# A change to a kernel

A Trainium2 kernel in raw Bass. Each change is traced through the code before it is run; then its result is given, and at the end why.

## The inputs

From the reference program:

~~~python
D_MODEL = 1024
BATCH = 1
SEQ = 512
DEPTH = 1
NSA_HEADS = 8
NSA_KV_GROUPS = 2
NSA_HPG = NSA_HEADS // NSA_KV_GROUPS
NSA_HEAD_DIM = 64
CMP_BLOCK = 32
CMP_STRIDE = 16
CMP_HIDDEN = 256
SLC_BLOCK = 64
SLC_COUNT = 16
WINDOW = 512
Q_BLOCK = 128
ROPE_THETA = 500000.0
ROPE_DIM = NSA_HEAD_DIM // 4
RET_HEADS = 4
RET_HEAD_DIM = 128
RET_CHUNK = 128
RET_ROT_BASE = 10000.0
MLP_HIDDEN = 4 * D_MODEL
NORM_EPS = 1e-6
NEG = -1e30
BIG = 1e30
NSA_Q_W = NSA_HEADS * NSA_HEAD_DIM
NSA_KV_W = NSA_KV_GROUPS * NSA_HEAD_DIM
RET_W = RET_HEADS * RET_HEAD_DIM
IN_SIZES = (NSA_Q_W, NSA_KV_W, NSA_KV_W, NSA_KV_W, NSA_KV_W, NSA_KV_W, NSA_KV_W, 3 * NSA_HEADS,
            RET_W, RET_W, RET_W, RET_W, D_MODEL, D_MODEL)
IN_WIDTH = sum(IN_SIZES)
CHUNK = 64
HEAD_DIM = 64
FOX_HEADS = 8
DSA_HEADS = 8
IDX_HEADS = 8
IDX_DIM = 32
TOPK_MAX = 256
ROPE_FRACTION = 4
D_FF = 2816
N_SUBLAYERS = 3
FOX_WIDTH = FOX_HEADS * HEAD_DIM
DSA_WIDTH = DSA_HEADS * HEAD_DIM
D_IN = sum(IN_SIZES_2)
def setup_inputs(seed=0):
    out = dict(first_inputs(seed))
    for name, value in second_inputs(seed + 1).items():
        if name != "x":
            out[name + "_2"] = value
    return out
def setup_inputs(seed=0):
    import zlib
    import numpy as np
    out = dict(_drawn_inputs(seed))
    spreads = {}
    factors = {'norm_mix': 3.777,
     'cmp_pos_k': 8.0,
     'cmp_pos_v': 3.876,
     'norm_mlp': 3.072,
     'norm_final': 2.802,
     'ada_b_2': 3.493,
     'norm_g_2': 4.241,
     'fox_f_bias_2': 64.0,
     'fox_qk_g_2': 8.0,
     'dsa_qk_g_2': 8.0}
    for name, (base, spread) in spreads.items():
        noise = np.random.default_rng([zlib.crc32(name.encode()), seed]).standard_normal(out[name].shape)
        drawn = base * np.exp(spread * noise) if base else spread * noise
        out[name] = jnp.asarray(drawn.astype(out[name].dtype))
    for name, factor in factors.items():
        out[name] = (out[name] * factor).astype(out[name].dtype)
    return out
~~~

## The kernel

This version passes the check below. Parts that the changes do not touch are left out, as marked.

~~~python
import math
from contextlib import ExitStack
import numpy as np
import concourse.bass as bass
from concourse import mybir
F32 = mybir.dt.float32
F32R = mybir.dt.float32r
I32 = mybir.dt.int32
ALU = mybir.AluOpType
ACT = mybir.ActivationFunctionType
AX = mybir.AxisListType.X
P = 128
S = 512
NT = S // P
D = 1024
KD = D // P
# ... lines 17 to 39 left out
def weight_stream():
    at, n = {}, 0
    for name, count in (("nsa", 10), ("rq", 4), ("cmpk", 4), ("rk", 4), ("cmpv", 4), ("rvg", 8), ("mixb1", 12), ("mixa1", 12), ("out1", 8),
                        ("up0", 16), ("down0", 16), ("up1", 16), ("down1", 16),
                        ("f1up0", 24), ("f1down0", 12), ("f1up1", 20), ("f1down1", 10),
                        ("fox", 8), ("dsa", 11), ("mixa2", 12), ("mixb2", 12), ("out2", 8),
# ... lines 46 to 49 left out
AT, N_SLABS = weight_stream()
def proj_blocks():
    rope = lambda t, i, trig, perm, scale=1.0: ("rope", t, i, trig, perm, scale)
# ... lines 53 to 89 left out
def mix_kernel(nc, T, out):
    with ExitStack() as ctx:
# ... lines 92 to 102 left out
        KB = 1024
# ... lines 104 to 109 left out
        R = used[0]
# ... lines 111 to 114 left out
        t4 = lambda name, at, n=4, dt=F32: sb(name, [P, n, S], dt, R + at * KB)
        rqT, rkT, qT, srg, kvT, rv = (t4(n, a) for n, a in (("rqT", 0), ("rkT", 8), ("qT", 16), ("srg", 24),
                                                         ("kvT", 32), ("rv", 44)))
        vrow = sb("vrow", [P, NT, 256], F32, R + 40 * KB)
        dmat = t4("dmat", 52)
# ... lines 120 to 126 left out
        blklo = sb("blklo", [P, CMP_S, 62], F32R, R + 56 * KB)
        partb = sb("partb", [P, KD, S], F32, R + 44 * KB)
        mixlo1 = sb("mixlo1", [P, KD, S], F32R, R + 44 * KB)
        mixhi1 = sb("mixhi1", [P, KD, S], F32R, R)
        gsig = t4("gsig", 32, 2)
        O1 = {"a": (t4("nsahi", 16, 4, F32R), t4("nsalo", 24, 4, F32R)),
              "b": (t4("rethi", 0, 4, F32R), t4("retlo", 8, 4, F32R))}
        fqT, fkT, dqT, fv = (t4(n, a) for n, a in (("fqT", 0), ("fkT", 8), ("dqT", 16), ("fv", 32)))
        rel = [t4("rel0", 24, 2), t4("rel1", 28, 2)]
# ... lines 136 to 142 stand in the diff
        score = t4("score", 60, 2)
        rowS = sb("rowS", [P, NT, 48], F32, R + 43 * KB)
        FThl = sb("FThl", [P, S], F32R, R + 44 * KB)
        FT = selx[0:8, 2, :]
        part2 = [t4("part2a", 32), t4("part2b", 44)]
        part2 = [part2[k // 4][:, k % 4, :] for k in range(KD)]
        mixlo2 = [t4("mixlo2a", 32, 4, F32R), t4("mixlo2b", 44, 4, F32R)]
        mixlo2 = [mixlo2[k // 4][:, k % 4, :] for k in range(KD)]
        mixhi2 = sb("mixhi2", [P, KD, S], F32R, R)
        O2 = {"a": (t4("foxhi", 0, 4, F32R), t4("foxlo", 8, 4, F32R)),
              "b": (t4("dsahi", 16, 4, F32R), t4("dsalo", 24, 4, F32R))}
# ... lines 154 to 177 left out
        late_a, late_b, late_c = t4("late_a", 24), t4("late_b", 48), t4("late_c", 56)
# ... lines 179 to 181 left out
        gsig2 = sb("gsig2", [P, 2, S], F32, used[0])
# ... lines 183 to 192 left out
        ps = ctx.enter_context(nc.psum_tensor("ps", [P, 8, S], F32))
# ... lines 194 to 202 left out
        w_used = sem("w_used")
# ... lines 204 to 230 left out
        ix_mm, ix_relu, ix_acc = sem("ix_mm"), sem("ix_relu"), sem("ix_acc")
# ... lines 232 to 275 left out
        mm = 0
        for name, blocks in BL.items():
            g, s = G0[name], AT[name]
            for b in blocks:
                s += {"A": 2, "B": 2, "K": 1, "G": 0}[b[0]]
                for x in range(n_out[b[0]]):
                    if b[0] != "G" and x == {"A": 3, "B": 1, "K": 3}[b[0]]:
                        OUT_DONE[g] = (w_used, s)
# ... lines 284 to 297 left out
        for d, name in enumerate(X_BEFORE_DOWN):
            for m in range(KD):
                DOWN_DONE[name, m] = (dn_done, 7 * d + m + 1) if m < KD - 1 else (w_used, AT[name] + DOWN_K[name])
        def one_done(done, name, n, c, slab):
            return (done, n + (5 if name[-1] == "2" else 1)) if c == 0 else (w_used, AT[name] + 3 * n + slab)
        UNITS1 = [(i, cc, b) for i in range(NT) for cc in range(2) for b in range(3)]
        BLOCKS1 = [1 if b == 0 else i + 1 for i, cc, b in UNITS1]
        TURNS1 = [sum(BLOCKS1[:u]) for u in range(len(UNITS1) + 1)]
        WIDTH1 = [N_CMP if b == 0 else (i + 1) * P for i, cc, b in UNITS1]
        UNITS2 = [("fox", i, cc) for i in reversed(range(NT)) for cc in range(2)]
# ... lines 308 to 328 stand in the diff
        MOD_END = [(46, 48), (50, 54), (56, 60), (62, 66), (68, 72), (0, 0)]
        UNITS = [(1, (2 * a, 2 * a + 1, 2 * a + 4, 2 * a + 5)) for a in range(2)]
        UNITS += [(i, range(2 * a, 2 * a + 2)) for i in (2, 3) for a in range(4)]
        SUMS = [0]
        for i, hs in UNITS:
            SUMS.append(SUMS[-1] + len(hs))
        ONES = col(C_AV + 1)
        def by_group(t, slot, c):
# ... lines 337 to 341 left out
        def _(sp):
# ... lines 343 to 368 left out
            def load_projection(name, w, start=0, end=N_SLABS):
                s = AT[name]
                for b in BL[name]:
# ... lines 372 to 376 left out
                    elif b[0] == "K":
# ... lines 378 to 393 left out
            def load_up(name, c0, ws):
# ... lines 395 to 398 left out
                step = 256 * (2 if len(ws) == 1 else 1)
                assert len(body) == 4
                with sp.Fori(0, n) as i:
                    for j, (w, q, b) in enumerate(body):
                        sp.wait_ge(w_split, i * 4 + (s0 + j - SLOTS + 1))
                        v = w[4 * q * P:4 * (q + 1) * P, :].rearrange("(k p) n -> p k n", p=P)
                        for a in (0, 64):
                            sp.dma_start(raw[a:a + 64, (s0 + j) % SLOTS, :].rearrange("p (k n) -> p k n", k=4),
                                         v[a:a + 64, :, bass.ds(i * step + (c0 + 256 * b), 256)])\
# ... lines 408 to 413 left out
                v = w.rearrange("(s p) n -> p s n", p=P)
                for q in range(4):
                    load_next(AT[name] + q, v[:, 4 * q:4 * q + 4, :])
            load_projection("rq", w_in)
            load_cmp("cmpk", T["cmp_k_w1"][0])
            load_projection("rk", w_in)
            load_cmp("cmpv", T["cmp_v_w1"][0])
            load_projection("rvg", w_in)
# ... lines 422 to 428 stand in the diff
                for n in range(4):
                    for q in range(2):
                        load_next(s, cols(w, 4 * q, gate + 256 * n, P))
                        s += 1
                    if heads_apart:
                        sp.wait_ge(w_split, s - SLOTS + 1)
                        for g in range(2):
                            sp.dma_start(
# ... lines 437 to 442 left out
            load_branch("mixb1", w_in, W1["gb"], T["w_proj_b"][0], False)
# ... lines 444 to 455 left out
            load_branch("mixa2", w_in_2, W2["ga"], T["w_br_fox_2"][0], False)
# ... lines 457 to 464 left out
        def _(pool):
            def low(s, i=None):
# ... lines 467 to 471 left out
                for lo, src, hi in parts:
                    last = pool.tensor_tensor(lo, src, hi.bitcast(F32), ALU.subtract)
# ... lines 474 to 493 left out
            lows(SLOTS, AT["mixb1"] + SLOTS)
            retention()
            lows(AT["mixb1"] + SLOTS, N_SLABS)
        @block.tensor
        def _(pe):
            after_compress = {"rk": 1, "rvg": 2}
            def three(out_, lhi, llo, rhi, rlo, first, last):
                pe.matmul(out_, lhi, rhi, start=first, stop=False)
                pe.matmul(out_, lhi, rlo, start=False, stop=False)
                return pe.matmul(out_, llo, rhi, start=False, stop=last)
# ... lines 504 to 529 left out
            def idle(n, count):
# ... lines 531 to 533 left out
                hi, _ = slab(s, 8)
                for _ in range(count):
                    pe.matmul(ps[:, 1, :], hi[:, 0, :], whi[:, s % SLOTS, 0:S], start=True, stop=True)
# ... lines 537 to 552 left out
            def projection(name, hn):
# ... lines 554 to 564 left out
                for n in range(len(blocks) + 2):
                    if n < len(blocks):
                        b = blocks[n]
                        if b[0] == "B":
                            banks = [bank(g + c) for c in range(2)]
                            for q in range(2):
                                pe.wait_ge(w_split, s + 1)
                                hi, lo = slab(s)
                                for x in range(8):
# ... lines 574 to 578 left out
                                    mm = three(ps[:, banks[c], :], hi[:, k, cc], lo[:, k, cc], hhi[:, kk, :], hlo[:, kk, :],
# ... lines 580 to 582 left out
                                mm.then_inc(w_used, 1)
# ... lines 584 to 588 left out
                        elif b[0] == "A":
                            banks = [bank(g + t) for t in range(NT)]
                            for q in range(2):
                                pe.wait_ge(w_split, s + 1)
                                hi, lo = slab(s)
                                for t in range(NT):
                                    tt = slice(t * P, t * P + P)
                                    for k in range(4):
                                        kk = 4 * q + k
                                        mm = three(ps[:, banks[t], 0:256], hhi[:, kk, tt], hlo[:, kk, tt], hi[:, k, :],
                                                   lo[:, k, :], kk == 0, kk == 7)
                                    if q == 1 and t < NT - 1:
                                        mm.then_inc(pj_mm, 1)
                                mm.then_inc(w_used, 1)
                                s += 1
                            g += NT
                        elif b[0] == "G":
                            pe.wait_ge(wsm_ready, b[3])
                            w, bk = b[1], bank(g)
                            for k in range(KD):
                                mm = three(ps[0:w, bk, :], wsmhi[:, k, 0:w], wsmlo[:, k, 0:w], hhi[:, k, :], hlo[:, k, :],
# ... lines 610 to 618 left out
                        else:
                            pe.wait_ge(w_split, s + 1)
                            hi, lo = slab(s, KD)
                            for t in range(NT):
                                tt = slice(t * P, t * P + P)
                                bk = bank(g)
                                for k in range(KD):
                                    mm = three(ps[:, bk, 0:P], hhi[:, k, tt], hlo[:, k, tt], hi[:, k, :], lo[:, k, :],
# ... lines 627 to 630 left out
                            mm.then_inc(w_used, 1)
# ... lines 632 to 682 left out
            def compress_hidden(kv):
# ... lines 684 to 686 left out
                for q in range(4):
                    s = AT[name] + q
                    pe.wait_ge(w_split, s + 1)
                    hi, lo = slab(s)
                    for k in range(4):
                        kk = 4 * q + k
                        mm = three(ps[0:62, 0, 0:256], blkhi[:, kk, :], blklo[:, kk, :], hi[:, k, :], lo[:, k, :],
                                   kk == 0, kk == CMP_S - 1)
                    mm.then_inc(w_used, 1)
# ... lines 696 to 723 left out
                mm.then_inc(mod_turned, 1)
            def index_unit(u):
                i, heads = UNITS[u]
                if u >= 1:
                    pe.wait_ge(ix_relu, u)
                n = (i + 1) * P
                for a, h in enumerate(heads):
                    rs = slice(32 * (h % 4), 32 * (h % 4) + 32)
                    mm = pe.matmul(ps[:, 6 + a % 2, a // 2 * n:a // 2 * n + n], iqT[rs, h // 4, i * P:(i + 1) * P],
# ... lines 733 to 758 stand in the diff
                        mm.then_inc(w_used, 1)
                    elif step > 0:
                        mm.then_inc((mb_g, mb_p)[step - 1], 1)
            def nsa_attention():
                def score_pair(u, p):
                    i, cc, b = UNITS1[u]
                    n, x = WIDTH1[u], 4 * u + 2 * p
                    if x >= 2:
                        pe.wait_ge(at_exp["nsa"], x - 1)
# ... lines 768 to 798 left out
                def branch_b(d, k0, k1):
                    branch("mixb1", d, k0, k1, O1["b"], (rt_done, 4))
                n = len(UNITS1)
                for r in range(n + 2):
# ... lines 803 to 805 left out
                    done = 0
                    for j in range(nb + 1):
                        if j == (nb + 1) // 2 and r < n:
                            branch_b(r, done, max(2, done))
                            done = max(2, done)
# ... lines 811 to 815 left out
                        if r < n and done < 4:
                            branch_b(r, done, done + 1)
                            done += 1
                        if j >= 1:
                            values(r - 2, j - 1)
                    if r < n:
                        branch_b(r, done, 4)
            def mix_last(name, outs, outs_ready):
                s = AT[name]
                b4, b8 = (4, 8) if name[-1] == "2" else (0, 0)
                for n in range(4):
                    for c in range(2):
                        pe.wait_ge(*((ma_sig, b8 + 2 * (n - 1) + c + 1) if n else (mb_m, b8 + 6 + c + 1)))
                    for q in range(2):
                        pe.wait_ge(w_split, s + 1)
                        hi, lo = slab(s)
                        for c in range(2):
                            for k in range(4):
                                kk = 4 * q + k
                                mm = three(ps[:, 6 + c, :], hi[:, k, P * c:P * c + P], lo[:, k, P * c:P * c + P],
# ... lines 836 to 838 left out
                        mm.then_inc(w_used, 1)
                        s += 1
                    pe.wait_ge(w_split, s + 1)
                    hi, lo = slab(s)
                    ohi, olo = outs
                    if n == 0:
                        pe.wait_ge(*outs_ready)
                    for c in range(2):
                        if n >= 1:
                            pe.wait_ge(ma_m, b8 + 2 * (n - 1) + c + 1)
                        for k in range(4):
                            mm = three(ps[:, c, :], hi[:, k, P * c:P * c + P], lo[:, k, P * c:P * c + P],
# ... lines 851 to 853 left out
                    mm.then_inc(w_used, 1)
# ... lines 855 to 860 left out
            def fd_attention():
# ... lines 862 to 876 left out
                        pe.wait_ge(f_ready, 1)
                    for g in range(2):
                        h = 2 * c + g
                        pe.matmul(ps[:, (x + g) % 3, 0:n], selr[:, h:h + 1].broadcast_to([P, P]), FThl[:, 0:n], start=False,
                                  stop=True).then_inc(at_qk["fd"], 1)
                def turn(u, j):
                    t = TURNS2[u] + j
                    if j == 0:
# ... lines 885 to 890 stand in the diff
                                              P3[u % 3][:, 2 * p + g, j * P:j * P + P], ident)
                    mm.then_inc(at_tr["fd"], 1)
                def values(u, j):
                    kind, i, cc = UNITS2[u]
                    t = TURNS2[u] + j
                    if u % 2 == 0 and u > 0 and j == 0:
                        pe.wait_ge(at_done["fd"], u // 2)
                    pe.wait_ge(at_pt["fd"], t + 1)
# ... lines 899 to 911 left out
                def filler(r, a, b):
                    for q in range(4 * FILL2[r] + a, 4 * FILL2[r] + b):
                        branch("mixa2", q // 4, q % 4, q % 4 + 1, O2["a"], (at_done["fd"], NT))
                n = len(UNITS2)
                for r in range(n + 2):
                    nb = BLOCKS2[r - 2] if r >= 2 else 0
                    quarters = 4 * (FILL2[r + 1] - FILL2[r])
                    if 2 * r < len(UNITS):
# ... lines 920 to 931 stand in the diff
                        if j >= 1:
                            values(r - 2, j - 1)
            def down(name, ahi, alo, ready, ready0, banks_free):
                K, s0 = DOWN_K[name], AT[name]
                def one(k, i=None, j=0):
                    if i is None:
                        s = s0 + k
                        pe.wait_ge(w_split, s + 1)
# ... lines 940 to 946 left out
                    hi, lo = slab(s, KD)
                    for m in range(KD):
                        if k == 0:
                            banks_free(m)
                        mm = three(ps[:, m, :], hi[:, m, :], lo[:, m, :], rhi, rlo, k == 0, False)
                    mm.then_inc(w_used, 1)
# ... lines 953 to 969 left out
                for m in range(KD):
                    for k in last:
                        hi, lo = slab(s0 + k, KD)
                        mm = three(ps[:, m, :], hi[:, m, :], lo[:, m, :], ahi[:, k, :],
# ... lines 974 to 976 left out
                mm.then_inc(w_used, tail)
            def up(h):
                s0, u0 = AT[f"up{h}"], 16 * h
                def blocks(i, first=False, before=()):
                    for b in range(2):
                        for q in range(2):
                            j = 2 * b + q
                            if j in before:
                                before[j]()
                            pe.wait_ge(w_split, i * 4 + (s0 + j + 1))
                            hi, lo = slab(s0 + j)
                            for x in range(8):
# ... lines 989 to 999 left out
                                mm = three(ps[:, ch, :], hi[:, k, P * c:P * c + P], lo[:, k, P * c:P * c + P],
# ... lines 1001 to 1003 left out
                            mm.then_inc(w_used, 1)
# ... lines 1005 to 1009 left out
            def ffn_up(f, h, hn):
# ... lines 1011 to 1013 left out
                def blocks(i, first=False, before=()):
                    for w, done, free in ((0, ff_g, ff_m1), (1, ff_u, ff_m2)):
                        for q in range(2):
                            j = 2 * w + q
                            if j in before:
                                before[j]()
                            pe.wait_ge(w_split, i * 4 + (s0 + j + 1))
                            hi, lo = slab(s0 + j)
                            for x in range(8):
# ... lines 1023 to 1033 left out
                                mm = three(ps[:, 2 * w + c, :], hi[:, k, P * c:P * c + P], lo[:, k, P * c:P * c + P],
                                           hhi[:, kk, :], hlo[:, kk, :], kk == 0, kk == 7)
                                if kk == 7 and c == 0:
                                    mm.then_inc(done, 1)
                            mm.then_inc(w_used, 1)
# ... lines 1039 to 1048 left out
            def ffn(f, hn):
                for h in range(2):
# ... lines 1051 to 1053 left out
                    def free(m):
                        if m < 4:
                            pe.wait_ge((ff_m1, ff_m2)[m // 2], u1)
                        elif f == 0 and h == 0:
# ... lines 1058 to 1060 left out
                        elif h == 1:
# ... lines 1062 to 1115 left out
        def _(sc):
            def high(s, i=None, per=SLOTS):
# ... lines 1118 to 1120 left out
                if i is None:
                    sc.wait_ge(w_landed[slot], 32 * (s // SLOTS + 1))
                    if s >= SLOTS:
                        sc.wait_ge(w_used, s - SLOTS + 1)
                else:
                    sc.wait_ge(w_landed[slot], i * 32 + 32 * (s // SLOTS + 1))
                    sc.wait_ge(w_used, i * SLOTS + (s - SLOTS + 1))
# ... lines 1128 to 1140 left out
            def norm(n, late=()):
                if n == 0:
# ... lines 1143 to 1151 left out
                    sc.activation(root[:, 0, :], early[:, 1:1 + NT], ACT.Sqrt, bias=col(C_EPS), scale=1.0 / D).then_inc(n_root, 1)
# ... lines 1153 to 1164 left out
                else:
                    e = STAT[n]
                    sc.activation(early[:, n + 2:n + 3], col(C_EPS), ACT.Sqrt)
                    for m in range(KD):
                        sc.wait_ge(x_ready, X_BEFORE_NORM[n] + m + 1)
                        sc.activation(SQUARES[m], xT[:, m, :], ACT.Square, scale=gtil[:, m:m + 1] if n == 3 else 1.0)\
# ... lines 1171 to 1186 left out
            def plain_highs(n, late):
                for m in range(KD):
                    sc.wait_ge(x_ready, X_BEFORE_NORM[n] + m + 1)
                    sc.activation(hhi[:, m, :], xT[:, m, :], ACT.Identity, scale=GAIN[n][:, m:m + 1]).then_inc(n_hi, 1)
# ... lines 1191 to 1195 left out
            def projection(name, hooks={}):
# ... lines 1197 to 1200 left out
                for n in range(len(BL[name]) + 2):
                    if n in hooks:
                        hooks[n]()
                    if n < len(BL[name]):
# ... lines 1205 to 1216 left out
                        for c in (b[4] if b[0] in "BK" else ()):
# ... lines 1218 to 1221 left out
                            elif c[0] == "silu":
# ... lines 1223 to 1227 left out
                            else:
                                if SLOT_FREE[name, v]:
                                    sc.wait_ge(pj_dve, SLOT_FREE[name, v])
                                scale = c[5] if c[0] == "rope" else 1.0
                                a = sc.activation(st[:, v % 4, :], o, ACT.Copy, scale=scale)
# ... lines 1233 to 1282 left out
            def nsa_attention():
                def exponentials(u, p):
                    for g in range(2):
# ... lines 1286 to 1290 left out
                        sc.activation(P3[u % 3][:, h, 0:WIDTH1[u]], ps[:, x % 3, 0:WIDTH1[u]], ACT.Exp, scale=-1.0,
# ... lines 1292 to 1305 left out
                for r in range(n + 2):
# ... lines 1307 to 1311 left out
                    for j in range(nb):
                        if j == (nb + 1) // 2 and r < n:
                            exponentials(r, 1)
                        copy_turned(r - 2, j)
                    if r < n and nb < 2:
                        exponentials(r, 1)
                    for h in {1: (0,), 2: (1,), 3: (2, 3)}.get(r, ()):
                        retention_high(h)
# ... lines 1320 to 1326 stand in the diff
                                sc.wait_ge(mb_m, (1 if m == 2 else 5) + c)
                            sc.activation(branch_gate("mixb1", m, c), ps[:, 6 + c, :], ACT.Tanh, scale=0.5).then_inc(mb_sig, 1)
                outputs(3)
            def mix_last(name, hi):
                b8 = 8 if name[-1] == "2" else 0
                for n in range(4):
                    for c in range(2):
                        sc.wait_ge(*one_done(ma_g, name, n, c, 2))
# ... lines 1335 to 1339 left out
                    for c in range(2):
                        sc.wait_ge(ma_t, b8 + 2 * n + c + 1)
                        sc.activation(hi[:, 2 * n + c, :], tmp[:, c, :], ACT.Copy).then_inc(ma_hi, 1)
            def fd_attention():
                def exponentials(u, p):
                    n = BLOCKS2[u] * P
                    for g in range(2):
# ... lines 1347 to 1351 left out
                        sc.activation(P3[u % 3][:, h, 0:n], ps[:, x % 3, 0:n], ACT.Exp, scale=-1.0,
# ... lines 1353 to 1360 left out
                    i = 3 - o if o < 4 else o - 4
                    sc.wait_ge(at_pv["fd"], TURNS2[2 * o + 2])
                    sc.activation(O2["ab"[o // 4]][0][:, :, i * P:(i + 1) * P], ps[:, 5, :].rearrange("p (c n) -> p c n", c=4),
                                  ACT.Copy).then_inc(at_hi["fd"], 1)
                def index_relu(u):
                    i, heads = UNITS[u]
                    w = (i + 1) * P * len(heads) // 2
                    sc.wait_ge(ix_mm, u + 1)
# ... lines 1369 to 1387 stand in the diff
                        index_relu(2 * r)
                    if r < n:
                        exponentials(r, 0)
                    for j in range(nb + 1):
                        if j == (nb + 1) // 2:
                            if 2 * r + 1 < len(UNITS):
# ... lines 1394 to 1402 stand in the diff
                sc.wait_ge(pj_ev, GEND["fox"])
                sc.activation(z, narrowT[0:8, :], ACT.Identity, bias=foxb[:, 0:1]).then_inc(f_z, 1)
                sc.wait_ge(f_e, 1)
                sc.activation(e, e, ACT.Exp, scale=-1.0).then_inc(f_l, 1)
                sc.wait_ge(f_e, 2)
                sc.activation(e, e, ACT.Ln).then_inc(f_l, 1)
            def forget_keys():
                sc.wait_ge(f_copied, 1)
                sc.activation(FThl[:, :], ps[:, 5, :], ACT.Copy).then_inc(f_hi, 1)
            def up(h):
                u0 = 16 * h
                counts, unit = ((MOD_UP0, ADA_SLOTS), (MOD_UP1, 24 + ADA_SLOTS))[h]
                for n in range(16):
                    if n % 2 == 0:
                        sc.wait_ge(up_mm, 8 * h + n // 2 + 1)
                    else:
                        sc.wait_ge(w_used, AT[f"up{h}"] + n + 1)
# ... lines 1420 to 1439 left out
            def ffn_up(f, h):
                u0 = 22 * f + 12 * h
                def chunks(i, units=(0, 0)):
                    at = lambda c, k: i * 2 + (u0 + c + k)
                    for c in range(2):
                        if c == 0:
                            sc.wait_ge(ff_g, i + (11 * f + 6 * h + 1))
                        else:
                            sc.wait_ge(w_used, i * 4 + (AT[f"f{f + 1}up{h}"] + 2))
                        sc.activation(st[:, c, :], ps[:, c, :], ACT.Sigmoid).then_inc(ff_sig, 1)
                    load_modulation(*units)
# ... lines 1451 to 1461 left out
                if f == 0 and h == 0:
                    for i in range(6):
                        ahead = lambda units: (min(units[0] + ADA_SLOTS, 72), min(units[1] + ADA_SLOTS, 72)) if units[1] else units
# ... lines 1465 to 1467 left out
                        elif i == 3:
                            sc.wait_ge(lt_sum, 2)
                            sc.activation(root[:, 2, :], ps[:, 6, 0:NT], ACT.Sqrt, bias=col(C_EPS)).then_inc(lt_root, 1)
                        elif i == 5:
# ... lines 1472 to 1478 left out
            def small_weights(count, parts):
                for lo, src in parts:
                    sc.dma_start(wsm[:, :, lo:lo + src.shape[2]], src).then_inc(ld_wsm, 16)
# ... lines 1482 to 1519 left out
            def compress_sigmoids(kv):
# ... lines 1521 to 1523 left out
                sc.wait_ge(w_used, AT[name] + 4)
# ... lines 1525 to 1579 left out
        def _(v_):
# ... lines 1581 to 1723 left out
            def compress_blocks(kv):
                ve.wait_ge(cm_shift, 64 * (kv + 1))
                if kv == 1:
                    ve.wait_ge(w_used, AT["cmpk"] + 4)
                pe_col = V2_PEK if kv == 0 else V2_PEV
                for g in range(2):
                    v = kshift[:, g, :].rearrange("p (c t) -> p t c", t=16)
                    for a in range(2):
                        last = ve.tensor_tensor(
# ... lines 1733 to 1748 left out
            def nsa_attention():
# ... lines 1750 to 1767 left out
                    link(ve.tensor_tensor(q22, q22, gate, ALU.mult))
                    for h in range(4):
                        w = P3[u % 3][:, h, 0:WIDTH1[u]]
                        ins = ve.tensor_scalar(w, w, q[:, h:h + 1], None, ALU.mult)
                    ins.then_inc(at_nrm["nsa"], 1)
                def outputs(i):
                    ve.wait_ge(at_hi["nsa"], i + 1)
                    hi, lo = (t[:, :, i * P:(i + 1) * P] for t in O1["a"])
# ... lines 1776 to 1782 stand in the diff
                    ve.wait_ge(mb_sig, 2 * n + c + 1)
                    ve.scalar_tensor_tensor(out=partb[:, 2 * n + c, :], in0=branch_gate("mixb1", n, c), scalar=1.0, in1=ps[:, 6 + c, :],
                                            op0=ALU.add, op1=ALU.mult).then_inc(mb_m, 1)
                ve.wait_ge(masks_ready, 1)
                ve.wait_ge(pj_ev, GEND["nsa"])
                first = gates[:, 0, :].rearrange("p (h b) -> p h b", b=3)[:, :, 0]
                link(ve.tensor_scalar(first, first, col(C_AV), None, ALU.mult))
                n = len(UNITS1)
# ... lines 1791 to 1803 left out
            def mix_last(name, part, hi, lo):
                b8 = 8 if name[-1] == "2" else 0
                for n in range(4):
# ... lines 1807 to 1816 left out
                    for c in range(2):
                        ve.wait_ge(ma_hi, b8 + 2 * n + c + 1)
                        ve.tensor_tensor(lo[2 * n + c], tmp[:, c, :], hi[:, 2 * n + c, :].bitcast(F32),
                                         ALU.subtract).then_inc(mx_ready, 1)
            def fd_attention():
# ... lines 1822 to 1837 left out
                    ve.wait_ge(at_exp["fd"], 4 * u + 4)
                    link(ve.reciprocal(q, ssum[:, u % 4, :]))
                    for h in range(4):
                        w = P3[u % 3][:, h, 0:BLOCKS2[u] * P]
                        ins = ve.tensor_scalar(w, w, q[:, h:h + 1], None, ALU.mult)
                    ins.then_inc(at_nrm["fd"], 1)
                def outputs(o):
                    i = 3 - o if o < 4 else o - 4
                    ve.wait_ge(at_hi["fd"], o + 1)
# ... lines 1847 to 1858 stand in the diff
                for r in range(n + 2):
                    if r >= 4 and r % 2 == 0:
                        outputs(r // 2 - 2)
                    half = (SELECTED[r] + SELECTED[r + 1]) // 2
                    if r < n:
# ... lines 1864 to 1869 stand in the diff
                        select(x)
                    if r < n:
# ... lines 1872 to 1880 stand in the diff
                link(ve.tensor_copy(twice[:, :], cst[0:8, C_ID:C_ID + P]))
                ve.tensor_copy(twice[:, 32:40], cst[0:8, C_ID:C_ID + 8])
                ve.wait_ge(f_z, 1)
                ve.scalar_tensor_tensor(out=e, in0=z, scalar=-1.0, in1=z, op0=ALU.mult, op1=ALU.max).then_inc(f_e, 1)
                ve.tensor_scalar(mn, z, 0.0, None, ALU.min)
                ve.wait_ge(f_l, 1)
                ve.tensor_scalar(e, e, 1.0, None, ALU.add).then_inc(f_e, 1)
                ve.wait_ge(f_l, 2)
                ve.tensor_tensor_scan(FT, mn, e, 0.0, ALU.add, ALU.subtract).then_inc(f_scan, 1)
# ... lines 1890 to 1899 left out
            def index_sums(u):
                i, heads = UNITS[u]
                n = (i + 1) * P
                w = score_of(i)
                ve.wait_ge(ix_relu, u + 1)
# ... lines 1905 to 1912 left out
            def select(x):
                i, step = x // N_SELECT + 1, x % N_SELECT
                w = score_of(i)
                if step == 0:
# ... lines 1917 to 1919 left out
                elif step == N_SELECT - 1:
                    ve.tensor_scalar(sel[:, i, 0:(i + 1) * P], w, (NEG + TAKEN) / 2, NEG, ALU.is_gt, ALU.mult)\
                      .then_inc(ix_sel, 1)
                elif step % 2:
# ... lines 1924 to 1926 left out
            def down(name, scale=None, n=None):
                for m in range(KD):
# ... lines 1929 to 1934 left out
                    if scale is None:
                        ve.tensor_tensor(xT[:, m, :], xT[:, m, :], ps[:, m, :], ALU.add).then_inc(x_ready, 1)
                    else:
                        ve.scalar_tensor_tensor(out=xT[:, m, :], in0=ps[:, m, :], scalar=scale[:, m:m + 1], in1=xT[:, m, :],
# ... lines 1939 to 1941 left out
                    elif n in STAT and 2 <= m <= 6:
# ... lines 1943 to 1998 left out
            def ffn_up(f, h):
                u0 = 22 * f + 12 * h
                def chunks(i, first=False, middle=lambda: None):
# ... lines 2002 to 2006 left out
                    for c in range(2):
                        if c == 0:
                            ve.wait_ge(ff_u, i + (11 * f + 6 * h + 1))
                        else:
                            ve.wait_ge(w_used, i * 4 + (AT[f"f{f + 1}up{h}"] + 4))
# ... lines 2012 to 2041 left out
            def ffn(f, scale):
                for h in range(2):
# ... lines 2044 to 2047 left out
                    down(f"f{f + 1}down{h}", scale, 4 if f == 0 and h == 1 else None)
# ... lines 2049 to 2093 left out
            mix_last("mixb2", part2, mixhi2, mixlo2)
# ... lines 2095 to 2097 left out
def constants():
# ... lines 2099 to 2104 left out
    for at, width, rot in ((C_PN, 64, 16), (C_PR, 128, 128), (C_PI, 32, 8)):
        half = rot // 2
        for m in range(P):
# ... lines 2108 to 2110 left out
            elif d < rot:
# ... lines 2112 to 2155 left out
~~~

## The check

Each version is built for the chip and then run in the instruction-level simulator with its race detector on. The run must end, and the outputs must be finite and agree with the reference within bounds. A version can fail by a data race, a semaphore race, a deadlock, NaN or inf, wrong values, a read of memory that it has not written, or a refusal by the build. The simulator fills memory that was never written with NaN and refuses most reads of bytes that still belong to an earlier tile.

## Change 1, to the kernel above

~~~diff
--- before.py
+++ after.py
@@ -136,7 +136,6 @@
         dkT = t4("dkT", 40, 1)
         dvrow = sb("dvrow", [P, NT, 64], F32, R + 42 * KB)
         iqT = t4("iqT", 46, 2)
-        gsig3 = t4("gsig3", 46, 2)
         ikT = t4("ikT", 50, 1)
         sel = t4("sel", 52, 4, F32R)
         selx = t4("selx", 52)
@@ -308,21 +307,27 @@
         UNITS2 += [("dsa", i, cc) for i in range(NT) for cc in range(2)]
         BLOCKS2 = [i + 1 for _, i, _ in UNITS2]
         TURNS2 = [sum(BLOCKS2[:u]) for u in range(len(UNITS2) + 1)]
-        FILL2 = [0] * 6 + [1, 2, 3, 4, 6, 8, 10, 13, 16, 19, 22, 24, 24]
+        FILL2 = [0, 2, 4, 4, 4, 4, 6, 8, 10, 12, 14, 16, 17, 19, 20, 21, 22, 23, 24]
         N_SELECT = 2 + 2 * (TOPK // 8)
-        SELECTED = [0, 0, 4, 12, 20, 27, 34, 40, 46, 57, 68, 78, 88, 96, 102, 102, 102, 102, 102]
+        SELECTED = [0, 0, 0, 4, 8, 10, 23, 36, 49, 59, 70, 79, 87, 95, 102, 102, 102, 102, 102]
         at_qk, at_max, at_exp, at_nrm, at_tr, at_pt, at_pv, at_hi, at_done = (
             {ph: sem(f"{ph}_{w}") for ph in ("nsa", "fd")} for w in ("qk", "max", "exp", "nrm", "tr", "pt", "pv", "hi", "done"))
         mb_g, mb_p, mb_sig, mb_m = (sem(n) for n in ("mb_g", "mb_p", "mb_sig", "mb_m"))
         ma_g, ma_p, ma_sig, ma_m, ma_t, ma_hi = (sem(n) for n in ("ma_g", "ma_p", "ma_sig", "ma_m", "ma_t", "ma_hi"))
         masks_ready = sem("masks_ready")
-        BRANCH = [(0, 0), (0, 1), (1, 0), (1, 1), (0, 2), (1, 2), (2, 0), (2, 1), (2, 2), (3, 0), (3, 1), (3, 2)]
+        BLOCK_ORDER = {"mixb1": (0, 1, 2, 3), "mixa2": (0, 3, 2, 1)}
+        BRANCH = {"mixb1": [(0, 0), (0, 1), (1, 0), (1, 1), (0, 2), (1, 2), (2, 0), (2, 1), (2, 2), (3, 0), (3, 1), (3, 2)],
+                  "mixa2": [(n, q) for n in BLOCK_ORDER["mixa2"] for q in (0, 1)] + [(n, 2) for n in BLOCK_ORDER["mixa2"]]}
         def branch_done(done, name, n, c, step):
-            return (done, n + (5 if name[-1] == "2" else 1)) if c == 0 else (w_used, AT[name] + BRANCH.index((n, step)) + 1)
+            if c == 0:
+                return done, BLOCK_ORDER[name].index(n) + (5 if name[-1] == "2" else 1)
+            return w_used, AT[name] + BRANCH[name].index((n, step)) + 1
+        def branch_bank(name, n, c, step):
+            return 3 + c if name == "mixa2" and n == 0 and step < 2 else 6 + c
         def branch_gate(name, n, c):
             if name == "mixb1":
                 return (gsig2 if n == 1 else gsig)[:, c, :]
-            return (gsig3 if n == 1 else gsig2)[:, c, :]
+            return gsig2[:, c, :] if n == 0 else part2[2 * n + c]
         MOD_UP0 = [1] * 8 + [0] * 8
         MOD_UP1 = [0] * 4 + [1] * 8 + [0] * 4
         MOD_MID = [(0, 0), (48, 50), (54, 56), (60, 62), (66, 68), (0, 0)]
@@ -422,7 +427,7 @@
             def load_branch(name, w, gate, wp, heads_apart):
                 s = AT[name]
                 if name in ("mixb1", "mixa2"):
-                    for n, step in BRANCH:
+                    for n, step in BRANCH[name]:
                         load_next(s, cols(w, 4 * step, gate + 256 * n, P) if step < 2 else cols(wp, 0, 256 * n, P))
                         s += 1
                     return
@@ -733,26 +738,34 @@
                                    ikT[rs, 0, 0:n], start=True, stop=True)
                 mm.then_inc(ix_mm, 1)
             def branch(name, d, k0, k1, outs, outs_ready):
-                (n, step), c = BRANCH[d // 2], d % 2
-                s, before = AT[name] + d // 2, 8 if name[-1] == "2" else 0
+                (n, step), c = BRANCH[name][d // 2], d % 2
+                s, before, x = AT[name] + d // 2, 8 if name[-1] == "2" else 0, BLOCK_ORDER[name].index(n)
                 if k0 == 0:
                     if c == 0:
                         pe.wait_ge(w_split, s + 1)
-                    if d < 2 and name == "mixa2":
-                        pe.wait_ge(ix_relu, len(UNITS))
+                    if name == "mixa2":
+                        if step == 0 and x == 1:
+                            pe.wait_ge(ix_relu, len(UNITS))
+                        elif step == 0 and x > 1:
+                            pe.wait_ge(mb_sig, before + 2 * (x - 1) + c + 1)
+                        elif step == 2 and x == 0:
+                            pe.wait_ge(mb_sig, before + 6 + c + 1)
+                            pe.wait_ge(*outs_ready)
+                        elif step == 2:
+                            pe.wait_ge(mb_m, before + 2 * (x - 1) + c + 1)
                     elif (n, step) in ((1, 0), (0, 2)):
                         pe.wait_ge(mb_sig, before + (1 if step == 0 else 3) + c)
                     elif step == 0 and n >= 2 or (n, step) == (1, 2):
                         pe.wait_ge(mb_m, before + 2 * (n - 1) + c + 1)
                     elif step == 2:
                         pe.wait_ge(mb_sig, before + 2 * n + c + 1)
-                    if (n, step) == (0, 2):
+                    if name == "mixb1" and (n, step) == (0, 2):
                         pe.wait_ge(*outs_ready)
                 hi, lo = slab(s)
                 rhi, rlo = (hhi, hlo) if step < 2 else outs
                 for k in range(k0, k1):
                     kk = 4 * step + k if step < 2 else k
-                    mm = three(ps[:, 6 + c, :], hi[:, k, P * c:P * c + P], lo[:, k, P * c:P * c + P],
+                    mm = three(ps[:, branch_bank(name, n, c, step), :], hi[:, k, P * c:P * c + P], lo[:, k, P * c:P * c + P],
                                rhi[:, kk, :], rlo[:, kk, :], kk == 0, kk == (7 if step < 2 else 3))
                 if k1 == 4 and k1 > k0:
                     if c == 1:
@@ -885,6 +898,8 @@
                         pe.wait_ge(at_nrm["fd"], u + 1)
                     if t >= 2:
                         pe.wait_ge(at_pt["fd"], t - 1)
+                    else:
+                        pe.wait_ge(mb_sig, 8 + t + 1)
                     for p in range(2):
                         for g in range(2):
                             mm = pe.transpose(ps[:, 3 + t % 2, (2 * g + p) * P:(2 * g + p + 1) * P],
@@ -920,12 +935,17 @@
                         index_unit(2 * r)
                     if r < n:
                         score_pair(r, 0)
+                    if r < 2:
+                        filler(r, 0, quarters // 2)
                     for j in range(nb + 1):
                         if j == (nb + 1) // 2:
                             if 2 * r + 1 < len(UNITS):
                                 index_unit(2 * r + 1)
                             if r < n:
                                 score_pair(r, 1)
+                        if r < 2:
+                            filler(r, quarters // 2, quarters)
+                            continue
                         if j < nb:
                             turn(r - 2, j)
                         filler(r, quarters * j // (nb + 1), quarters * (j + 1) // (nb + 1))
@@ -1320,7 +1340,7 @@
                     if r < n:
                         if r % 2:
                             high(AT["mixb1"] + r // 2 + SLOTS)
-                        (m, step), c = BRANCH[r // 2], r % 2
+                        (m, step), c = BRANCH["mixb1"][r // 2], r % 2
                         if step == 1:
                             sc.wait_ge(*branch_done(mb_g, "mixb1", m, c, 1))
                             if m >= 2:
@@ -1369,19 +1389,19 @@
                     if u >= 2:
                         sc.wait_ge(ix_acc, SUMS[u - 1])
                     sc.activation(rel[u % 2][:, :, 0:w], ps[:, 6:8, 0:w], ACT.Relu, scale=32 ** -0.5).then_inc(ix_relu, 1)
-                def filled(r):
-                    for d in range(FILL2[r], FILL2[r + 1]):
-                        (n, step), c = BRANCH[d // 2], d % 2
+                def filled(units):
+                    for d in units:
+                        (n, step), c = BRANCH["mixa2"][d // 2], d % 2
                         if c == 1:
                             high(AT["mixa2"] + d // 2 + SLOTS)
                         if step == 1:
                             sc.wait_ge(*branch_done(mb_g, "mixa2", n, c, 1))
-                            if n >= 2:
-                                sc.wait_ge(mb_m, 8 + (1 if n == 2 else 5) + c)
-                            sc.activation(branch_gate("mixa2", n, c), ps[:, 6 + c, :], ACT.Tanh, scale=0.5).then_inc(mb_sig, 1)
+                            sc.activation(branch_gate("mixa2", n, c), ps[:, branch_bank("mixa2", n, c, 1), :], ACT.Tanh,
+                                          scale=0.5).then_inc(mb_sig, 1)
                 n = len(UNITS2)
                 for r in range(n + 2):
                     nb = BLOCKS2[r - 2] if r >= 2 else 0
+                    units = range(FILL2[r], FILL2[r + 1])
                     if r >= 4 and r % 2 == 0:
                         outputs(r // 2 - 2)
                     if 2 * r < len(UNITS):
@@ -1394,9 +1414,10 @@
                                 index_relu(2 * r + 1)
                             if r < n:
                                 exponentials(r, 1)
+                            filled(units[:-1])
                         if j < nb:
                             copy_turned(r - 2, j)
-                    filled(r)
+                    filled(units[-1:])
                 outputs(7)
             def forget():
                 z, e = score[0:8, 0, :], score[0:8, 1, :]
@@ -1776,7 +1797,7 @@
                     ve.tensor_tensor(lo, ps[:, 5, :].rearrange("p (c n) -> p c n", c=4), hi.bitcast(F32), ALU.subtract)\
                       .then_inc(at_done["nsa"], 1)
                 def branch_b(d):
-                    (n, step), c = BRANCH[d // 2], d % 2
+                    (n, step), c = BRANCH["mixb1"][d // 2], d % 2
                     if step < 2:
                         return
                     ve.wait_ge(*branch_done(mb_p, "mixb1", n, c, 2))
@@ -1847,12 +1868,12 @@
                     hi, lo = (t[:, :, i * P:(i + 1) * P] for t in O2["ab"[o // 4]])
                     ve.tensor_tensor(lo, ps[:, 5, :].rearrange("p (c n) -> p c n", c=4), hi.bitcast(F32), ALU.subtract)\
                       .then_inc(at_done["fd"], 1)
-                def filled(r):
-                    for d in range(FILL2[r], FILL2[r + 1]):
-                        (n, step), c = BRANCH[d // 2], d % 2
+                def filled(units):
+                    for d in units:
+                        (n, step), c = BRANCH["mixa2"][d // 2], d % 2
                         if step == 2:
                             ve.wait_ge(*branch_done(mb_p, "mixa2", n, c, 2))
-                            ve.wait_ge(mb_sig, 8 + 2 * n + c + 1)
+                            ve.wait_ge(mb_sig, 8 + 2 * BLOCK_ORDER["mixa2"].index(n) + c + 1)
                             ve.scalar_tensor_tensor(out=part2[2 * n + c], in0=branch_gate("mixa2", n, c), scalar=1.0, in1=ps[:, 6 + c, :],
                                                     op0=ALU.add, op1=ALU.mult).then_inc(mb_m, 1)
                 n = len(UNITS2)
@@ -1864,6 +1885,8 @@
                         maxima(r, 0)
                     if 1 <= r <= n:
                         normalise(r - 1)
+                    if r >= 1:
+                        filled(range(FILL2[r - 1], FILL2[r])[-1:])
                     if 1 <= r and 2 * r - 1 < len(UNITS):
                         index_sums(2 * r - 1)
                     for x in range(SELECTED[r], half):
@@ -1872,9 +1895,10 @@
                         maxima(r, 1)
                     if 2 * r < len(UNITS):
                         index_sums(2 * r)
-                    filled(r)
+                    filled(range(FILL2[r], FILL2[r + 1])[:-1])
                     for x in range(half, SELECTED[r + 1]):
                         select(x)
+                filled(range(FILL2[n + 1], FILL2[n + 2])[-1:])
                 outputs(7)
             def forget():
                 z, e, mn = score[0:8, 0, :], score[0:8, 1, :], selx[0:8, 3, :]
~~~

### Trace

1. The hunks in order.
   - `gsig3` (R+46..50 KB) is dropped.
   - `FILL2` and `SELECTED` get new values. `BRANCH` becomes per name, with `BLOCK_ORDER` (0,3,2,1) for mixa2. `branch_done` indexes by position. `branch_bank` puts block 0's gate in banks 3 and 4. `branch_gate` gives `gsig2` to block 0 and `part2[2n+c]` to the others.
   - `load_branch` follows the new order.
   - PE `branch` has new waits and banks; `turn` waits on `mb_sig` for t<2; fillers are placed in rounds 0 and 1.
   - ACT `nsa_attention` is renamed only. ACT `filled` takes a list, loses its `mb_m` wait, and splits into `units[:-1]` and `units[-1:]`.
   - DVE `branch_b` is renamed. DVE `filled` is split, its last unit postponed one round.

2. Tables. n=16, rounds 0..17, so 19 entries are needed. `FILL2` has 19 and ends at 24; `SELECTED` has 19 and ends at 102. mixa2 units by d//2: 0 (0,0), 1 (0,1), 2 (3,0), 3 (3,1), 4 (2,0), 5 (2,1), 6 (1,0), 7 (1,1), 8..11 the step-2 products of 0,3,2,1. Rounds: r0 d=0,1; r1 d=2,3; r5 d=4,5; r6 6,7; r7 8,9; r8 10,11; r9 12,13; r10 14,15; r11 16; r12 17,18; then one each for r13 to r17 (19..23). Loader, PE, ACT and DVE all index the same list, so slabs agree.

3. Semaphore numbers. mixb1 leaves `mb_sig` and `mb_m` at 8, `mb_g` and `mb_p` at 4. For mixa2, `mb_g` c=0 reaches 5,6,7,8 in positions 0..3, and `branch_done` asks index+5. `mb_sig` gives 9,10 (block 0), 11,12 (3), 13,14 (2), 15,16 (1). DVE asks `8 + 2 * index + c + 1`, the same numbers. For c=1, `w_used` asks AT+position+1, incremented with that slab's last matmul. All agree; `mix_last` still finds `mb_m` at 15 and 16.

4. Do banks 3 and 4 collide with transposes? d=0..3 accumulate there in rounds 0 and 1. The gate activation reads bank 3 and raises `mb_sig` to 9, bank 4 to 10. `turn` t=0 writes bank 3 after `pe.wait_ge(mb_sig, 8 + t + 1)` = 9; t=1 waits 10; t=2 waits `at_pt` 1. Score banks are x%3 (0..2), index banks 6 and 7, values bank 5. Closed on that side.

5. What frees banks 3 and 4 before d=0? `branch` has no bank wait at x==0, step 0. On PE it follows `index_unit(0)` and `score_pair(0,0)`, which read projected operands; the waits guarding the projections' evacuation are in left-out lines 855-876. The printed lines show no conflict, and no verdict can be rested on the hidden ones.

6. Banks 6 and 7. d=4 and d=5 wait `ix_relu` ≥ 10; UNITS has 2+8=10, issued two per round through r4, so the last relu has read. d=8 waits `mb_sig` 11, d=9 waits 12, d=12 and 13 wait 13 and 14: each is the previous gate leaving the bank. d=16 and 17 wait 15 and 16, plus `at_done` 4. d=18 waits `mb_m` 9, d=19 waits 10, up to d=23 with 14. Each names the previous reader of that bank, so the PSUM collision that the Trainium skill describes for two engines in one bank is excluded here.

7. Gate bytes: does `part2` still hold live operands when written early? `part2a` is 32..40 KB, `part2b` 44..52.
   - Block 3, `part2[6,7]` = 48..52 KB: upper `iqT` and `ikT`. The write is at r6 after the matmul that followed `ix_relu` 10, so index matmuls have read.
   - Block 2, `part2[4,5]` = 44..48 KB: `FThl` and lower `iqT`. The last fox score is u=7 in r7; the gate waits r8's matmul. The skill on the tensor engine states that matmuls complete in program order, so `FThl` is finished with.
   - Block 1, `part2[2,3]` = 36..40 KB: upper half of `fv`. The last fox values are u=7 in round 9; the gate follows d=14 in r10. Ordered.
   - Block 0's product, `part2[0,1]` = 32..36 KB, is written after d=16 in r11, again after fox values.
   `dkT` (40..42) and `dvrow` (42..43) are untouched.

8. Removed ACT `mb_m` waits protected gate buffers used twice. Now `gsig2` serves only block 0 in mixa2 and each other block has its own `part2` rows. DVE reads `part2[2n+c]` as in0 and writes the same elements, an exact in-place `scalar_tensor_tensor` with its second input in PSUM: one PSUM input, legal. `gsig2` is now written at r1 instead of r7 or later; its mixb1 reader raised `mb_m`, which the passed phase consumed. Whether another name lies over `gsig2` is in left-out lines 183-192.

9. Deadlock in ACT's mid-round wait? At r8, nb=3, mid=2: ACT waits `mb_g` for d=10 after copying turns 0 and 1. PE needs copy j-2 for turn j and copy j-1 for `values(j-1)`, so it runs through j=3's filler before needing copy 2. d=10 ends at quarter 4, and 8*3//4=6 is reached at j=2. With nb=4 it is 8*3//5=4, also j=2. No cycle.

10. r12 is the tight one: units 17,18, nb=2, mid=1. ACT's `high` for d=17 waits `w_used` AT+9. PE j=1 runs quarters 2..4: the first two finish d=17 and increment, then d=18 waits `mb_m` 9. DVE performs d=16 in r12 after `normalise(11)`, which needs only round-11 exponentials and `maxima(12,0)`. `exponentials(12,1)` needs `score_pair(12,1)`, issued before that filler. It advances.

11. Rounds 0 and 1: PE does d=0 between the score pairs, then `index_unit(1)` waits `ix_relu` 1, ACT's first act. ACT's d=1 `high` waits `w_used` AT+1, at the end of PE's round. At r1 ACT then emits 9 and 10, needed by PE in r2. No cycle. The tail: d=22 waits `mb_m` 13, from d=20 run by DVE in r15; d=23 waits 14, from d=21 in r16; d=23 itself is consumed after the loop.

12. `SELECTED`: 102 = 3 × 34. Block i=1 ends at 34, reached in r6 (target 36); i=2 at 68, in r9 (70); i=3 at 102, in r13. The dsa units for i=1,2,3 start at rounds 10, 12, 14. Selection starts in r2, after `index_sums(0)` and `(1)`. Index sums end in r5, before x=33 writes `sel`. In time.

13. Weighing: counts, byte overlaps and waits close where printed. The riskiest new access is d=0 writing bank 3 in round 0, whose predecessor is hidden; the next is `part2[2,3]` over `fv`, closed by the `mb_g` wait on d=14 behind round 9's values. The forecast is that the version passes.

Verdict before the run: it passes the check (chance of passing: 77 in 100).

### Result

The version passed the check. It also gave the right result on a Trainium2 chip.

## Why change 1 passed

A near version deadlocked:

~~~text
DeadlockException: Deadlock detected!
simulate(): machine quiescent with 29 timeline(s) still parked — deadlock:
  Core 0: PE waits for ACT, ACT waits for PE.
  The program has branches, so an instruction said to be still to come may never run.
  Core 0: PE is stuck at I-8613 (Matmult, kernel.py:924): fd_pt (Sem220) is 38 and must be >= 39. ACT I-12431 (Activation, kernel.py:1379) would add 1, but comes 2 instruc
~~~

From that version to this one:

~~~diff
--- before.py
+++ after.py
@@ -1415,8 +1415,8 @@
                             if r < n:
                                 exponentials(r, 1)
-                            filled(units[:1])
+                            filled(units[:-1])
                         if j < nb:
                             copy_turned(r - 2, j)
-                    filled(units[1:])
+                    filled(units[-1:])
                 outputs(7)
             def forget():
@@ -1887,5 +1887,5 @@
                         normalise(r - 1)
                     if r >= 1:
-                        filled(range(FILL2[r - 1], FILL2[r])[1:])
+                        filled(range(FILL2[r - 1], FILL2[r])[-1:])
                     if 1 <= r and 2 * r - 1 < len(UNITS):
                         index_sums(2 * r - 1)
@@ -1896,7 +1896,8 @@
                     if 2 * r < len(UNITS):
                         index_sums(2 * r)
-                    filled(range(FILL2[r], FILL2[r + 1])[:1])
+                    filled(range(FILL2[r], FILL2[r + 1])[:-1])
                     for x in range(half, SELECTED[r + 1]):
                         select(x)
+                filled(range(FILL2[n + 1], FILL2[n + 2])[-1:])
                 outputs(7)
             def forget():
~~~

The easiest place to break is round 17, where ACT's in-order queue must both copy turns and wait for mixa2 unit d=23. `FILL2` gives that round one unit and `BLOCKS2[15]` is 4, so ACT's middle is j=2. At each j PE runs the quarters from `quarters * j // (nb + 1)` up to `quarters * (j + 1) // (nb + 1)`, that is 0, 1, 1, 1 and 1 of them over j=0..4, so d=23 ends only at j=4.

The near version's `filled(units[:1])` put d=23 before `copy_turned(15, 2)`. There `high(AT["mixa2"] + d // 2 + SLOTS)` waits for `w_used` of d=23's slab. PE at j=3 reaches `values(15, 2)`. With `TURNS2[15]` = 36 that is t=38, and `pe.wait_ge(at_pt["fd"], t + 1)` asks 39. The message shows exactly that: `fd_pt` is 38 and must reach 39, and ACT's increment is still to come. The message as shown does not print ACT's own wait, but it says that ACT waits for PE. Between the copies of t=37 and t=38 the near version's ACT has only d=23's `high`, whose printed wait on PE is `w_used`.

`filled(units[:-1])` is empty for a one-unit round, and `filled(units[-1:])` runs after all four copies, so PE passes j=3 and j=4. The rule comes from the code: a wait must not stand on a queue ahead of the increment its producer needs first.

The trace in hindsight. Steps 9 and 10 ask the right question of ACT's mid-round wait, but ACT's queue in round 17, where the near version hung, is not traced; step 11 covers only d=23's `mb_m` wait and its use after the loop.

Step 9 is false: "At r8, nb=3, mid=2". `BLOCKS2[6]` is 1, so mid is 1 and d=10 ends at j=0. No two-unit round has nb=4.

Step 10 is right about PE's quarters 2, 3 and 4 at j=1, but false in one place. "needs only round-11 exponentials and maxima(12,0)": `outputs(4)` comes first and waits `at_hi` 5, and d=16 has its own `mb_p` and `mb_sig` waits.

Step 8's "used twice" is wrong for `gsig2`: before the change `branch_gate` gave it to blocks 0, 2 and 3 of mixa2.

Step 5, and step 8 on overlaps of `gsig2`, rested on left-out lines; the simulator pass settles both for the simulator.

To carry over. When filler work with a wait is placed inside a loop on an in-order queue, trace the one-unit round with the most blocks. Check that the producer finishes that unit without needing a copy queued behind the wait.
